# A change to a kernel

A Trainium2 kernel in Tile. Each change is traced through the code before it is run; then its result is given, and at the end why.

## The inputs

From the reference program:

~~~python
D_MODEL = 2048
BATCH = 1
SEQ = 256
DEPTH = 1
N_SUB = 3
D_FF = 5632
POOL_WINDOWS = (2, 4, 8, 16)
POOL_GROUPS = len(POOL_WINDOWS)
POOL_GROUP_W = D_MODEL // 8
POOL_W = POOL_GROUPS * POOL_GROUP_W
HEAD_DIM = 64
N_HEADS = 16
N_KV_HEADS = 2
GQA_GROUP = N_HEADS // N_KV_HEADS
WINDOW = 128
BLK = 128
NUM_BUCKETS = 32
MAX_EXACT = NUM_BUCKETS // 2
REL_MAX_DIST = 128
EPS = 1e-6
NEG_INF = -1e30
IN_SPLITS = (POOL_W, N_HEADS * HEAD_DIM, N_KV_HEADS * HEAD_DIM, N_KV_HEADS * HEAD_DIM, D_MODEL, D_MODEL)
IN_W = sum(IN_SPLITS)
kernel_name = "hybrid_pool_swa_gated_macaron_block"
_drawn_inputs = setup_inputs
def setup_inputs(seed: int = 0) -> dict:
    key = jax.random.key(seed)
    ks = jax.random.split(key, 24)
    L = DEPTH
    def dense(k, shape, fan_in):
        return jax.random.normal(k, shape, jnp.float32) * (fan_in ** -0.5)
    def gain(k, shape, s=0.05):
        return 1.0 + s * jax.random.normal(k, shape, jnp.float32)
    return {
        "x": jax.random.normal(ks[0], (BATCH, SEQ, D_MODEL), jnp.float32),
        "c": jax.random.normal(ks[1], (BATCH, D_MODEL), jnp.float32),
        "w_ada": dense(ks[2], (L, D_MODEL, 3 * N_SUB * D_MODEL), D_MODEL),
        "b_ada": 0.02 * jax.random.normal(ks[3], (L, 3 * N_SUB * D_MODEL), jnp.float32),
        "g_ffn1": gain(ks[4], (L, D_MODEL)),
        "w_ffn1_gu": dense(ks[5], (L, D_MODEL, 2 * D_FF), D_MODEL),
        "w_ffn1_down": dense(ks[6], (L, D_FF, D_MODEL), D_FF),
        "g_mix": gain(ks[7], (L, D_MODEL)),
        "w_in": dense(ks[8], (L, D_MODEL, IN_W), D_MODEL),
        "pool_mix": dense(ks[9], (L, POOL_GROUPS, POOL_GROUP_W, POOL_GROUP_W), POOL_GROUP_W),
        "pool_scale": gain(ks[10], (L, POOL_W), 0.1),
        "w_pool_up": dense(ks[11], (L, POOL_W, D_MODEL), POOL_W),
        "q_gain": gain(ks[12], (L, HEAD_DIM)),
        "k_gain": gain(ks[13], (L, HEAD_DIM)),
        "sinks": jax.random.normal(ks[14], (L, N_HEADS), jnp.float32),
        "rel_bias": 0.5 * jax.random.normal(ks[15], (NUM_BUCKETS, N_HEADS), jnp.float32),
        "w_attn_up": dense(ks[16], (L, N_HEADS * HEAD_DIM, D_MODEL), N_HEADS * HEAD_DIM),
        "w_o": dense(ks[17], (L, D_MODEL, D_MODEL), D_MODEL),
        "g_ffn2": gain(ks[18], (L, D_MODEL)),
        "w_ffn2_gu": dense(ks[19], (L, D_MODEL, 2 * D_FF), D_MODEL),
        "w_ffn2_down": dense(ks[20], (L, D_FF, D_MODEL), D_FF),
    }
def setup_inputs(seed=0):
    import zlib
    import numpy as np
    out = dict(_drawn_inputs(seed))
    spreads = {}
    factors = {'g_ffn1': 2.735,
     'g_mix': 3.112,
     'q_gain': 8.0,
     'k_gain': 8.0,
     'sinks': 21.376,
     'g_ffn2': 3.079}
    for name, (base, spread) in spreads.items():
        noise = np.random.default_rng([zlib.crc32(name.encode()), seed]).standard_normal(out[name].shape)
        drawn = base * np.exp(spread * noise) if base else spread * noise
        out[name] = __import__('jax').numpy.asarray(drawn.astype(out[name].dtype))
    for name, factor in factors.items():
        out[name] = (out[name] * factor).astype(out[name].dtype)
    return out
~~~

## The kernel

This version passes the check below.

~~~python
from contextlib import ExitStack
import concourse.bass as bass
import concourse.tile as tile
from concourse import mybir
from concourse._compat import with_exitstack
from concourse.masks import make_identity
F32 = mybir.dt.float32
F32R = mybir.dt.float32r
BF16 = mybir.dt.bfloat16
AF = mybir.ActivationFunctionType
ALU = mybir.AluOpType
AX = mybir.AxisListType
P = 128
D = 2048
S = 256
T = S // P
DFF = 5632
KD = D // P
KF = DFF // P
NH, NKV, HD = 16, 2, 64
POOL_WINDOWS = (2, 4, 8, 16)
PW = 1024
GW = 256
EPS = 1e-6
NEG = -1e30
CW = 512
SW = 1024
NB = 32
TOE = 384
RAW = 6
T2 = 3
TAIL = 4
NS = 6
@with_exitstack
def trunk_layer(ctx, tc, x, c, w_ada, b_ada, g_ffn1, w_ffn1_gu, w_ffn1_down, g_mix, w_in,
                pool_mix, pool_scale, w_pool_up, q_gain, k_gain, sinks, rel_bias, w_attn_up,
                w_o, g_ffn2, w_ffn2_gu, w_ffn2_down, pool_w, onehot, out):
    nc = tc.nc
    pool = lambda name, bufs=1, **kw: ctx.enter_context(tc.tile_pool(name=name, bufs=bufs, **kw))
    const = pool("const")
    sb = pool("sb")
    ps = pool("ps", space=bass.MemoryType.PSUM)
    dram = pool("dram", space=bass.MemoryType.DRAM)
    uid = [0]
    def nm(s):
        uid[0] += 1
        return f"{s}_{uid[0]}"
    def t_(shape, tag, bufs=1, dt=F32):
        return sb.tile(list(shape), dt, tag=tag, bufs=bufs, name=nm(tag))
    cur, rr = [0], [0]
    def bank_at(i, shape):
        return ps.tile(list(shape), F32, tag=f"bank{i}", name=nm("bank"))
    def bank(shape=(P, CW)):
        rr[0] = (rr[0] + 1) % 4
        return bank_at((1 - cur[0]) * 4 + rr[0], shape)
    ident = const.tile([P, P], F32, name="ident")
    make_identity(nc, ident)
    ones_f = const.tile([P, P], F32, name="ones_f")
    nc.gpsimd.memset(ones_f, 1.0)
    ones = const.tile([P, P], F32R, name="ones")
    nc.vector.tensor_copy(ones, ones_f)
    c_row = t_([KD, P], "t2", T2)
    nc.sync.dma_start(c_row, c[0].rearrange("(k p) -> k p", p=P))
    cb = bank((P, KD))
    nc.tensor.transpose(cb, c_row, ident[:KD, :KD])
    cs = const.tile([P, KD], F32, name="cs")
    nc.scalar.activation(cs, cb, AF.Silu)
    ada_v = w_ada[0].rearrange("(k p) n -> p k n", p=P)
    mcol = const.tile([P, 9, KD], F32, name="mcol")
    gates = {}
    def acc_sum(b, a):
        w = a.shape[1]
        hi = t_([P, w], "t2", T2, F32R)
        lo = t_([P, w], "t2", T2, F32R)
        nc.scalar.copy(hi, a)
        nc.vector.tensor_tensor(lo, a, hi.bitcast(F32), ALU.subtract)
        nc.tensor.matmul(b, ones, hi, start=True, stop=False)
        nc.tensor.matmul(b, ones, lo, start=False, stop=True)
    def mod_col(j, b, c0):
        k, n = c0 // P, b.shape[1] // P
        d = t_([P, n, P], "t2", T2)
        nc.vector.tensor_tensor(d, b.rearrange("p (a q) -> p a q", a=n),
                                ident.unsqueeze(1).to_broadcast([P, n, P]), ALU.mult)
        m = mcol[:, j, k:k + n]
        nc.vector.tensor_reduce(m, d, AX.X, ALU.add)
        i, o = j // 3, j % 3
        bc = bcol[:, (2 * i + o) * KD + k:(2 * i + o) * KD + k + n]
        if o == 0:
            nc.vector.tensor_tensor(m, m, bc, ALU.add)
        else:
            nc.vector.scalar_tensor_tensor(out=m, in0=m, scalar=1.0, in1=bc, op0=ALU.add, op1=ALU.add)
            nc.vector.tensor_tensor(m, m, gcol[:, i * KD + k:i * KD + k + n], ALU.mult)
    def ada_item(j, c0, i, a):
        if i == 0:
            a.append(t_([P, SW], "acc", 2))
            if j % 3 == 2:
                nc.gpsimd.memset(a[0], 0.0)
                nc.sync.dma_start(a[0][0:1, :], b_ada[0:1, j * D + c0:j * D + c0 + SW])
        raw = t_([P, 2, SW], "raw", RAW)
        nc.sync.dma_start(raw, ada_v[:, 2 * i:2 * i + 2, j * D + c0:j * D + c0 + SW])
        for k in range(2):
            sc = cs[:, 2 * i + k:2 * i + k + 1]
            if i == k == 0 and j % 3 != 2:
                nc.vector.tensor_scalar_mul(a[0], raw[:, k, :], sc)
            else:
                nc.vector.scalar_tensor_tensor(out=a[0], in0=raw[:, k, :], scalar=sc, in1=a[0],
                                               op0=ALU.mult, op1=ALU.add)
        if i < 7:
            return
        for o in range(0, SW, CW):
            b = bank()
            acc_sum(b, a[0][:, o:o + CW])
            if j % 3 == 2:
                if j not in gates:
                    gates[j] = t_([P, D], "gate", 1)
                nc.scalar.activation(gates[j][:, c0 + o:c0 + o + CW], b, AF.Copy, scale=1.0 if j == 5 else 0.5)
            else:
                mod_col(j, b, c0 + o)
    side, sidec = [], [0, 0]
    def ada_side(js, rate):
        sidec[:] = [0, rate]
        for j, c0 in js:
            a = []
            side.extend(lambda j=j, c0=c0, i=i, a=a: ada_item(j, c0, i, a) for i in range(8))
    def flush():
        while side:
            side.pop(0)()
    class Set:
        def __init__(self, w, nk, cols, stat, flip=True):
            self.w, self.nk, self.stat = w, nk, stat
            c0, cw = self.cols = cols
            self.chunks = [(o, min(CW, cw - o)) for o in range(0, cw, CW)]
            if flip:
                cur[0] = 1 - cur[0]
            self.banks = [[bank_at(cur[0] * 4 + 2 * t + i, (P, w)) for i, (_, w) in enumerate(self.chunks)]
                          for t in range(T)]
        def load(self, k0, n):
            c0, cw = self.cols
            raw = t_([P, n, cw], "raw", RAW)
            nc.sync.dma_start(raw, self.w[k0 * P:(k0 + n) * P, c0:c0 + cw].rearrange("(k p) n -> p k n", p=P))
            return raw
        def prep(self, k, raw_k, extra=False, fine=False):
            c0, cw = self.cols
            if extra:
                wx = t_([P, 2, cw], "sg", 1, F32R)
                wh, wl = wx[:, 0, :], wx[:, 1, :]
            else:
                wh = t_([P, cw], "wh", 3, F32R)
                wl = t_([P, cw], "wl", 3, F32R)
            nc.scalar.copy(wh, raw_k)
            step = CW if fine else cw
            for o in range(0, cw, step):
                e = slice(o, o + step)
                nc.vector.tensor_tensor(wl[:, e], raw_k[:, e], wh[:, e].bitcast(F32), ALU.subtract)
            return k, wh, wl, self.stat(k)
        def mm(self, item, t, chunks=None, k0=0, k1=None):
            k, wh, wl, (hi, lo) = item
            first, last = k == k0, k == (self.nk if k1 is None else k1) - 1
            sl = slice(t * P, (t + 1) * P)
            ch = [(i, slice(*self.chunks[i])) for i in range(len(self.chunks))]
            ch = [(i, slice(o.start, o.start + o.stop)) for i, o in ch if chunks is None or i in chunks]
            for i, o in ch:
                nc.tensor.matmul(self.banks[t][i], hi[:, sl], wh[:, o], start=first, stop=False)
            for i, o in ch:
                nc.tensor.matmul(self.banks[t][i], lo[:, sl], wh[:, o], start=False, stop=False)
            for i, o in ch:
                nc.tensor.matmul(self.banks[t][i], hi[:, sl], wl[:, o], start=False, stop=last)
        def step(self, k, raw_k, k0=0, k1=None):
            item = self.prep(k, raw_k)
            for t in range(T):
                self.mm(item, t, None, k0, k1)
    def run(s, hooks=None, k0=0, k1=None):
        grp = min(2 * SW // s.cols[1], 4)
        k1 = s.nk if k1 is None else k1
        for ka in range(k0, k1, grp):
            n = min(grp, k1 - ka)
            raw = s.load(ka, n)
            for k in range(n):
                s.step(ka + k, raw[:, k, :])
                if hooks and (ka + k) in hooks:
                    hooks[ka + k]()
            sidec[0] += sidec[1]
            while side and sidec[0] >= 1:
                sidec[0] -= 1
                side.pop(0)()
        return s.banks
    def pair_T(src, f0, dst_fn):
        b = bank()
        for f in range(2):
            for t in range(T):
                nc.tensor.transpose(b[:, (2 * f + t) * P:(2 * f + t + 1) * P], src(t, f0 + f), ident)
        dst_fn(f0, b)
    ssq = const.tile([P, T, 5], F32, name="ssq")
    nc.gpsimd.memset(ssq, 2 * EPS)
    st = const.tile([P, 8, T], F32, name="st")
    def sumsq(t, n):
        junk = t_([P, CW], "junk", 1, BF16)
        nc.scalar.activation(junk, x_sb[:, t, n * CW:(n + 1) * CW], AF.Square, scale=(D / 2) ** -0.5,
                             accum_out=ssq[:, t, n:n + 1])
    def rsqrt2(v2, s0, r0, a):
        nc.scalar.activation(s0, v2, AF.Sqrt, scale=0.5)
        nc.vector.reciprocal(r0, s0)
        if v2.shape[1] == 1:
            nc.vector.scalar_tensor_tensor(out=a, in0=v2, scalar=r0, in1=r0, op0=ALU.mult, op1=ALU.mult)
        else:
            nc.vector.tensor_tensor(a, r0, r0, ALU.mult)
            nc.vector.tensor_tensor(a, a, v2, ALU.mult)
        nc.vector.tensor_scalar(a, a, -0.25, 1.5, ALU.mult, ALU.add)
    def rstd(t):
        v2, s0, r0, a = (st[:, i, t:t + 1] for i in range(4))
        nc.vector.tensor_reduce(v2, ssq[:, t, :], AX.X, ALU.add)
        rsqrt2(v2, s0, r0, a)
    def scaled(n, t):
        xn = t_([P, CW], "t2", T2)
        nc.vector.tensor_scalar(xn, x_sb[:, t, n * CW:(n + 1) * CW], st[:, 2, t:t + 1], st[:, 3, t:t + 1],
                                ALU.mult, ALU.mult)
        return xn
    def h_T(xn):
        b = bank()
        for f in range(4):
            nc.tensor.transpose(b[:, f * P:(f + 1) * P], xn[:, f * P:(f + 1) * P], ident)
        return b
    def h_mod(b, n, t, jb, hh, hl, fine=False, fs=range(4)):
        h = t_([P, 4, P], "t2", T2)
        ks = [(f, 4 * n + f) for f in fs]
        d = lambda k, w: (slice(None), slice(k, k + w), slice(t * P, (t + 1) * P))
        for f, k in ks:
            g_, b_, src = mcol[:, jb + 1, k:k + 1], mcol[:, jb, k:k + 1], b[:, f * P:(f + 1) * P]
            if fine and t == 0 and f % 2 == 0:
                nc.vector.tensor_scalar(h[:, f, :], src, g_, b_, ALU.mult, ALU.add)
            else:
                nc.scalar.activation(h[:, f, :], src, AF.Identity, scale=g_, bias=b_)
            if fine:
                nc.scalar.copy(hh[d(k, 1)], h[:, f:f + 1, :])
                nc.vector.tensor_tensor(hl[d(k, 1)], h[:, f:f + 1, :], hh[d(k, 1)].bitcast(F32), ALU.subtract)
        if not fine:
            e = d(4 * n, 4)
            nc.scalar.copy(hh[e], h)
            nc.vector.tensor_tensor(hl[e], h, hh[e].bitcast(F32), ALU.subtract)
    def h_tok(n, t, jb, hh, hl):
        h_mod(h_T(scaled(n, t)), n, t, jb, hh, hl)
    def new_h():
        return t_([P, KD, S], "hh", 1, F32R), t_([P, KD, S], "hl", 1, F32R)
    def split_stat(src, kept=None):
        cache = {}
        def halves(hi, lo, k, n):
            nc.scalar.copy(hi, src[:, k:k + n, :])
            nc.vector.tensor_tensor(lo, src[:, k:k + n, :], hi.bitcast(F32), ALU.subtract)
            return hi, lo
        def stat(k):
            ka = k - k % 2
            c = cache if kept is None or not 4 <= k < 4 + KD else kept[2]
            if ka not in c:
                n = min(2, src.shape[1] - ka)
                if c is cache:
                    hl_ = [t_([P, 2, S], tag, 2, F32R)[:, :n, :] for tag in ("sh", "sl")]
                else:
                    hl_ = [a[:, ka - 4:ka - 2, :] for a in kept[:2]]
                c[ka] = halves(*hl_, ka, n)
            hi, lo = c[ka]
            return hi[:, k - ka, :], lo[:, k - ka, :]
        return stat
    def residual(banks, c0, jgate, after, toks=range(T), chunks=range(2)):
        for t in toks:
            for i in chunks:
                cs_ = slice(c0 + i * CW, c0 + (i + 1) * CW)
                y = t_([P, CW], "t2", T2)
                nc.vector.tensor_tensor(y, banks[t][i], gates[jgate][:, cs_], ALU.mult)
                nc.vector.tensor_tensor(x_sb[:, t, cs_], x_sb[:, t, cs_], y, ALU.add)
                after(t, (c0 + i * CW) // CW)
    def sqrt_table():
        nc.scalar.activation(st[:, 6, 0:1], ssq[:, 1, 1:2], AF.Sqrt)
    def tail(s, c0, jgate, after):
        items = []
        for ka in range(s.nk - TAIL, s.nk, 2):
            raw = s.load(ka, 2)
            for k in range(2):
                items.append(s.prep(ka + k, raw[:, k, :], extra=len(items) == TAIL - 1, fine=True))
        for i in range(2):
            for it in items:
                s.mm(it, 0, (i,))
        residual(s.banks, c0, jgate, after, (0,))
        yield
        for i in range(2):
            for it in items:
                s.mm(it, 1, (i,))
        residual(s.banks, c0, jgate, after, (1,), (0,))
        yield
        residual(s.banks, c0, jgate, after, (1,), (1,))
    def transition(s, c0, jgate, jb, nxt):
        tl = tail(s, c0, jgate, sumsq)
        next(tl)
        rstd(0)
        xn = scaled(0, 0)
        next(tl)
        hh, hl = new_h()
        h_mod(h_T(xn), 0, 0, jb, hh, hl, True)
        n = nxt(lambda k: (hh[:, k, :], hl[:, k, :]))
        items = []
        for ka in range(0, TAIL, 2):
            raw = n.load(ka, 2)
            for k in range(2):
                items.append(n.prep(ka + k, raw[:, k, :], extra=len(items) == TAIL - 1, fine=True))
            if ka == 0:
                next(tl, None)
                rstd(1)
                xn = scaled(0, 1)
        for it in items:
            n.mm(it, 0)
        h_mod(h_T(xn), 0, 1, jb, hh, hl, True)
        for t in range(T):
            h_tok(1, t, jb, hh, hl)
        for it in items:
            n.mm(it, 1)
        ht = lambda m: (lambda: [h_tok(m, t, jb, hh, hl) for t in range(T)])
        run(n, {4: ht(2), 8: ht(3)}, TAIL)
        return n.banks, hh, hl
    def store_T(src, f0, n, actT):
        def dst(f, b):
            k = f0 // P + f
            nc.scalar.copy(actT[:, k:k + 2, :].rearrange("p a b -> p (a b)"), b)
        return [lambda f=f: pair_T(lambda t, f: src[:, t, f * P:(f + 1) * P], f, dst) for f in range(0, n // P, 2)]
    def silu_to(sg, g):
        for t in range(T):
            for i in range(len(g[0])):
                nc.scalar.activation(sg[:, t, i * CW:(i + 1) * CW], g[t][i], AF.Silu)
    def times(sg, u):
        for t in range(T):
            for i in range(len(u[0])):
                a = sg[:, t, i * CW:(i + 1) * CW]
                nc.vector.tensor_tensor(a, u[t][i], a, ALU.mult)
    def hook(fs):
        return {3: lambda: [f() for f in fs]} if fs else None
    def ffn(w_gu, w_down, hh, hl, actT, f0, pend, sg, g, jgate, after):
        stat = lambda k: (hh[:, k, :], hl[:, k, :])
        while f0 < DFF:
            fw = min(SW, DFF - f0)
            if sg is None:
                if g is None:
                    g = run(Set(w_gu, KD, (f0, fw), stat), hook(pend))
                    pend = []
                sg = t_([P, T, fw], "sg", 1)
                silu_to(sg, g)
                g = None
            times(sg, run(Set(w_gu, KD, (DFF + f0, fw), stat), hook(pend)))
            pend = store_T(sg, f0, fw, actT)
            sg = None
            f0 += fw
        kept = (*new_h(), {})
        s = Set(w_down, KF, (0, SW), split_stat(actT, kept))
        b = run(s, hook(pend))
        residual(b, 0, jgate, after)
        if jgate == 2:
            sqrt_table()
        s = Set(w_down, KF, (SW, SW), split_stat(actT, kept))
        run(s, None, 0, KF - TAIL)
        flush()
        return s
    x_sb = const.tile([P, T, D], F32, name="x_sb")
    def ada_block(c0, w, shared):
        acc, banks = [], []
        nk = SW // w
        def f(k0):
            raw = t_([P, nk, 2, w], "raw", RAW)
            for j in (1, 0):
                nc.sync.dma_start(raw[:, :, j, :], ada_v[:, k0:k0 + nk, j * D + c0:j * D + c0 + w])
            if k0 == 0:
                banks.extend(bank((P, w)) for _ in range(2))
                acc.append(t_([P, 2, w], "acc", 2))
            for kk in range(k0, k0 + nk):
                sc, r = cs[:, kk:kk + 1], raw[:, kk - k0]
                if shared and kk % 2 == 0:
                    for j in range(2):
                        nc.tensor.matmul(banks[j], sc.to_broadcast([P, P]), r[:, j, :], start=kk == 0, stop=False)
                elif kk == (1 if shared else 0):
                    nc.vector.tensor_scalar_mul(acc[0], r, sc)
                else:
                    nc.vector.scalar_tensor_tensor(out=acc[0], in0=r, scalar=sc, in1=acc[0],
                                                   op0=ALU.mult, op1=ALU.add)
            if k0 + nk == KD:
                for j in (1, 0):
                    nc.tensor.matmul(banks[j], ones_f, acc[0][:, j, :], start=not shared, stop=True)
                    mod_col(j, banks[j], c0)
        return [lambda k0=k0: f(k0) for k0 in range(0, KD, nk)]
    nc.sync.dma_start(x_sb, x[0].rearrange("(t p) d -> p t d", p=P))
    KG, KB = 3 * KD + PW // P, 6 * KD
    gcol = const.tile([P, KG], F32, name="gcol")
    bcol = const.tile([P, KB], F32, name="bcol")
    grow = t_([KG, P], "t2", T2)
    for i, g in enumerate((g_ffn1, g_mix, g_ffn2, pool_scale)):
        n = g.shape[1] // P
        nc.sync.dma_start(grow[i * KD:i * KD + n, :], g[0].rearrange("(k p) -> k p", p=P))
    brow = t_([KB, P], "t2", T2)
    for i in range(3):
        nc.sync.dma_start(brow[2 * KD * i:2 * KD * (i + 1), :],
                          b_ada[0, 3 * i * D:(3 * i + 2) * D].rearrange("(k p) -> k p", p=P))
    for col, row in ((gcol, grow), (bcol, brow)):
        n = row.shape[0]
        b = bank((P, n))
        nc.tensor.transpose(b, row, ident[:n, :n])
        nc.vector.tensor_copy(col, b)
    psc = gcol[:, 3 * KD:]
    for t in range(T):
        for n in range(4):
            sumsq(t, n)
        rstd(t)
    for f in ada_block(0, 256, True):
        f()
    hh, hl = new_h()
    hstat = lambda k: (hh[:, k, :], hl[:, k, :])
    actT = t_([P, KF, S], "big", 1)
    part = [actT[:, a:a + 8, :].rearrange("p a b -> p (a b)").rearrange("p (t n) -> p t n", t=T)
            for a in (20, 28, 36, 12, None, 4)[:NS] if a]
    part.insert(4, t_([P, T, SW], "sg", 1))
    cols = [(i // 2 * SW + i % 2 * DFF, SW) for i in range(NS)]
    xT = [h_T(scaled(0, t)) for t in range(T)]
    for t in range(T):
        h_mod(xT[t], 0, t, 0, hh, hl, True, (0, 1))
    for n in range(4):
        nxt = ada_block((n + 1) * CW, CW, False) if n < 3 else []
        for i in range(NS):
            s = Set(w_ffn1_gu[0], KD, cols[i], hstat)
            for q in range(2):
                k0 = 4 * n + 2 * q
                if n == i == 0 and q == 1:
                    for f in ada_block(256, 256, True):
                        f()
                    for t in range(T):
                        h_mod(xT[t], 0, t, 0, hh, hl, True, (2, 3))
                raw = s.load(k0, 2)
                for k in range(2):
                    s.step(k0 + k, raw[:, k, :], 4 * n, 4 * n + 4)
                if n < 3 and 2 * i + q == (9 if n == 0 else 8):
                    for t in range(T):
                        h_tok(n + 1, t, 0, hh, hl)
                if nxt and 2 * i + q >= (1 if n == 0 else 0):
                    nxt.pop(0)()
            for t in range(T):
                for c_ in range(2):
                    a = part[i][:, t, c_ * CW:(c_ + 1) * CW]
                    b = s.banks[t][c_]
                    if n == 0:
                        nc.scalar.copy(a, b)
                    else:
                        nc.vector.tensor_tensor(a, b, a, ALU.add)
                    if n == 3 and i % 2 == 0:
                        nc.scalar.activation(a, a, AF.Silu)
                    if n == 3 and i % 2 == 1:
                        g = part[i - 1][:, t, c_ * CW:(c_ + 1) * CW]
                        nc.vector.tensor_tensor(g, a, g, ALU.mult)
    pend = sum((store_T(part[2 * i], i * SW, SW, actT) for i in range(NS // 2)), [])
    ada_side([(j, c) for j in (2, 4, 3) for c in (0, SW)] + [(7, 0)], 0.82)
    s = ffn(w_ffn1_gu[0], w_ffn1_down[0], hh, hl, actT, NS // 2 * SW, pend, part[4] if NS == 5 else None, None, 2, sumsq)
    WI = w_in[0]
    QO, KO, UO, GA, GB = PW, PW + NH * HD, 0, PW + NH * HD + 2 * NKV * HD, PW + NH * HD + 2 * NKV * HD + D
    rel = const.tile([NB + 1, NH], F32, name="rel")
    nc.gpsimd.memset(rel[NB:NB + 1, :], NEG)
    nc.sync.dma_start(rel[0:NB, :], rel_bias)
    oh = t_([NB + 1, TOE], "t2", T2)
    nc.sync.dma_start(oh, onehot)
    toe = dram.tile([NH, TOE], F32, name="toe")
    def toeplitz():
        bt = bank((P, TOE))
        nc.tensor.matmul(bt[:NH, :], rel, oh, start=True, stop=True)
        rt = t_([NH, TOE], "t2", T2)
        nc.vector.tensor_copy(rt, bt[:NH, :])
        nc.sync.dma_start(toe, rt)
    toeplitz()
    sink = const.tile([P, NH], F32, name="sink")
    nc.sync.dma_start(sink, sinks[0:1, :].to_broadcast([P, NH]))
    gq = const.tile([P, 2], F32, name="gq")
    for hf in range(2):
        nc.sync.dma_start(gq[hf * HD:(hf + 1) * HD, 0:1], q_gain[0].rearrange("(p o) -> p o", o=1))
        nc.sync.dma_start(gq[hf * HD:(hf + 1) * HD, 1:2], k_gain[0].rearrange("(p o) -> p o", o=1))
    nc.vector.tensor_scalar_mul(gq[:, 0:1], gq[:, 0:1], HD ** -0.5)
    flip = const.tile([P, P], F32, name="flip")
    nc.gpsimd.memset(flip, 0.0)
    nc.gpsimd.affine_select(out=flip, in_=flip, compare_op=ALU.not_equal, fill=1.0, base=-(P - 1),
                            pattern=[[1, P]], channel_multiplier=1)
    def carve(o, *shape):
        n = 1
        for s_ in shape:
            n *= s_
        assert o + n <= KF * S
        a = big[:, o:o + n]
        if len(shape) == 2:
            return a.rearrange("p (a b) -> p a b", b=shape[1])
        return a.rearrange("p (a b c) -> p a b c", b=shape[1], c=shape[2])
    def evac(banks, dst):
        for t in range(T):
            for i, b in enumerate(banks[t]):
                w = b.shape[1]
                nc.scalar.copy(dst[:, t, i * CW:i * CW + w], b)
    b, hh, hl = transition(s, SW, 2, 3, lambda stat: Set(WI, KD, (QO, PW), stat, flip=False))
    big = t_([P, KF * S], "big", 1)
    q_sb = carve(0, T, PW)
    mixT = carve(0, 8, S)
    attnT = carve(2048, 8, S)
    u_sb = carve(4096, T, PW)
    kv_sb = carve(6144, T, 256)
    qT = carve(6656, 8, S)
    kT = carve(8704, NKV, S)
    vR = carve(9216, T, P)
    lg = carve(9472, 4, TOE)
    poolw = carve(9472, 4, TOE)
    sa_ = carve(4096, T, SW)
    mT = carve(6144, KD, S)
    nc.sync.dma_start(poolw, pool_w.rearrange("g p n -> p g n"))
    ada_side([(j, c) for j in (5, 6) for c in (0, SW)] + [(7, SW)], 0.56)
    evac(b, q_sb)
    evac(run(Set(WI, KD, (KO, 256), hstat)), kv_sb)
    NQK = NH + NKV
    qs = const.tile([P, 6, T, NQK], F32, name="qs")
    def qk_norm():
        for t in range(T):
            for o, src, h0, nh in ((0, q_sb, 0, 8), (CW, q_sb, 8, 8), (0, kv_sb, NH, NKV)):
                w = nh * HD
                sq = t_([P, w], "t2", T2)
                nc.vector.tensor_tensor(sq, src[:, t, o:o + w], src[:, t, o:o + w], ALU.mult)
                nc.vector.tensor_reduce(qs[:, 0, t, h0:h0 + nh], sq.rearrange("p (h d) -> p h d", d=HD), AX.X, ALU.add)
        nc.vector.tensor_scalar(qs[:, 1], qs[:, 0], 2.0 / HD, 2 * EPS, ALU.mult, ALU.add)
        rsqrt2(qs[:, 1], qs[:, 2], qs[:, 3], qs[:, 4])
        nc.vector.tensor_tensor(qs[:, 5], qs[:, 3], qs[:, 4], ALU.mult)
        for t in range(T):
            q3 = q_sb[:, t, :].rearrange("p (h d) -> p h d", d=HD)
            nc.vector.tensor_tensor(q3, q3, qs[:, 5, t, 0:NH].unsqueeze(2).to_broadcast([P, NH, HD]), ALU.mult)
            k3 = kv_sb[:, t, 0:P].rearrange("p (h d) -> p h d", d=HD)
            nc.vector.tensor_tensor(k3, k3, qs[:, 5, t, NH:NQK].unsqueeze(2).to_broadcast([P, NKV, HD]), ALU.mult)
        for a in range(0, 8, 2):
            def dst(f0, b):
                nc.scalar.activation(qT[:, f0:f0 + 2, :].rearrange("p a b -> p (a b)"), b, AF.Copy, scale=gq[:, 0:1])
            pair_T(lambda t, f: q_sb[:, t, f * P:(f + 1) * P], a, dst)
        b = bank()
        for kv in range(NKV):
            for t in range(T):
                o = kv * S + (T - 1 - t) * P
                kd = t_([P, 2, HD], "t2", T2)
                for r in range(2):
                    nc.vector.tensor_copy(kd[:, r, :], kv_sb[:, t, kv * HD:(kv + 1) * HD])
                nc.tensor.matmul(b[:, o:o + P], kd.rearrange("p a b -> p (a b)"), flip, start=True, stop=True)
        nc.scalar.activation(kT.rearrange("p a b -> p (a b)"), b, AF.Copy, scale=gq[:, 1:2])
        b = bank((P, S))
        for t in range(T):
            nc.tensor.matmul(b[:, t * P:(t + 1) * P], flip, kv_sb[:, t, P:2 * P], start=True, stop=True)
        nc.scalar.copy(vR.rearrange("p a b -> p (a b)"), b)
    HB = 4
    am = const.tile([P, 8, 2, HB], F32, name="am")
    def heads(h0):
        l, kv = lg, h0 // 8
        bias = [t_([P, 2, S], "sh", 2) for _ in range(2)]
        for i in range(2):
            nc.sync.dma_start(bias[i], bass.AP(tensor=toe[:].tensor, offset=toe[:].offset + (h0 + 2 * i) * TOE,
                                               ap=[[1, P], [TOE, 2], [1, S]]))
        for i in range(HB):
            h = h0 + i
            r = slice((h % 2) * HD, (h % 2 + 1) * HD)
            b = bank((P, TOE))
            nc.tensor.matmul(b[:, 0:S], qT[r, h // 2, P:2 * P], kT[r, kv, :], start=True, stop=True)
            nc.tensor.matmul(b[:, S:TOE], qT[r, h // 2, 0:P], kT[r, kv, P:2 * P], start=True, stop=True)
            nc.vector.tensor_tensor(l[:, i, 0:S], b[:, 0:S], bias[i // 2][:, i % 2, :], ALU.add)
            nc.vector.tensor_tensor(l[:, i, S:TOE], b[:, S:TOE], bias[i // 2][:, i % 2, 0:P], ALU.add)
        m, ng, sm, es, rc, dn = (am[:, i] for i in range(6))
        for blk, (a, e) in enumerate(((0, S), (S, TOE))):
            nc.vector.tensor_reduce(m[:, blk, :], l[:, :, a:e], AX.X, ALU.max)
            nc.vector.tensor_tensor(m[:, blk, :], m[:, blk, :], sink[:, h0:h0 + HB], ALU.max)
            nc.vector.tensor_tensor(es[:, blk, :], sink[:, h0:h0 + HB], m[:, blk, :], ALU.subtract)
        nc.vector.tensor_scalar_mul(ng, m, -1.0)
        nc.scalar.activation(es, es, AF.Exp)
        for i in range(HB):
            for blk, (a, e) in enumerate(((0, S), (S, TOE))):
                nc.scalar.activation(l[:, i, a:e], l[:, i, a:e], AF.Exp, bias=ng[:, blk, i:i + 1],
                                     accum_out=sm[:, blk, i:i + 1])
        nc.vector.tensor_tensor(dn, sm, es, ALU.add)
        nc.vector.reciprocal(rc, dn)
        for i in range(HB):
            for blk, (a, e) in enumerate(((0, S), (S, TOE))):
                nc.vector.tensor_scalar_mul(l[:, i, a:e], l[:, i, a:e], rc[:, blk, i:i + 1])
    def heads_out(h0):
        l, kv = lg, h0 // 8
        pT = t_([P, 3, HB, P], "sg", 1)
        for i in range(HB):
            b = bank((P, TOE))
            for g in range(3):
                nc.tensor.transpose(b[:, g * P:(g + 1) * P], l[:, i, g * P:(g + 1) * P], ident)
            nc.scalar.copy(pT[:, :, i, :], b.rearrange("p (g q) -> p g q", g=3))
        b1 = bank((P, 2, P))
        b0 = bank((P, 2, P))
        for hf in range(2):
            r = slice(hf * HD, (hf + 1) * HD)
            vs = slice(kv * HD, (kv + 1) * HD)
            nc.tensor.matmul(b1[r], vR[:, 1, vs], pT[:, 0, hf::2, :], start=True, stop=False)
            nc.tensor.matmul(b1[r], vR[:, 0, vs], pT[:, 1, hf::2, :], start=False, stop=True)
            nc.tensor.matmul(b0[r], vR[:, 0, vs], pT[:, 2, hf::2, :], start=True, stop=True)
        a = h0 // 2
        nc.vector.tensor_copy(attnT[:, a:a + 2, P:2 * P], b1)
        nc.vector.tensor_copy(attnT[:, a:a + 2, 0:P], b0)
    def pooling():
        pT_ = t_([P, 8, S], "sg", 1)
        for a in range(0, 8, 2):
            b = bank((P, 2, S))
            g = a // 2
            for f in range(2):
                lhs = lambda t: u_sb[:, t, (a + f) * P:(a + f + 1) * P]
                nc.tensor.matmul(b[:, f, :], lhs(0), poolw[:, g, 0:S], start=True, stop=False)
                nc.tensor.matmul(b[:, f, P:S], lhs(1), poolw[:, g, S:TOE], start=False, stop=True)
            nc.vector.tensor_copy(pT_[:, a:a + 2, :], b)
        pm = t_([P, 8, GW], "raw", RAW)
        nc.sync.dma_start(pm, pool_mix[0].rearrange("g (k p) d -> p (g k) d", p=P))
        for g in range(4):
            for dd in range(2):
                b = bank((P, S))
                for k in range(2):
                    nc.tensor.matmul(b, pm[:, 2 * g + k, dd * P:(dd + 1) * P], pT_[:, 2 * g + k, :],
                                     start=k == 0, stop=k == 1)
                a = 2 * g + dd
                nc.scalar.activation(mixT[:, a, :], b, AF.Copy, scale=psc[:, a:a + 1])
    evac(run(Set(WI, KD, (UO, PW), hstat), {6: qk_norm}), u_sb)
    def sig(banks, s):
        for t in range(T):
            for i in range(2):
                nc.scalar.activation(s[:, t, i * CW:(i + 1) * CW], banks[t][i], AF.Sigmoid)
        return s
    H = lambda f, h0: (lambda: f(h0))
    hk = {1: pooling, 3: H(heads, 0), 9: lambda: (heads_out(0), heads(4)), 15: H(heads_out, 4)}
    hk2 = {1: H(heads, 8), 7: lambda: (heads_out(8), heads(12)), 13: H(heads_out, 12)}
    for half_ in range(2):
        c0 = half_ * SW
        sa = sig(run(Set(WI, KD, (GA + c0, SW), hstat), hk), sa_)
        yp = run(Set(w_pool_up[0], 8, (c0, SW), split_stat(mixT)))
        for t in range(T):
            for i in range(2):
                a = sa[:, t, i * CW:(i + 1) * CW]
                nc.vector.tensor_tensor(a, yp[t][i], a, ALU.mult)
        sgb = sig(run(Set(WI, KD, (GB + c0, SW), hstat), hk2 if half_ == 0 else None), t_([P, T, SW], "sg", 1))
        ya = run(Set(w_attn_up[0], 8, (c0, SW), split_stat(attnT)))
        for t in range(T):
            for i in range(2):
                a = sgb[:, t, i * CW:(i + 1) * CW]
                nc.vector.tensor_tensor(a, ya[t][i], a, ALU.mult)
                nc.vector.tensor_tensor(a, a, sa[:, t, i * CW:(i + 1) * CW], ALU.add)
        def tr(sgb=sgb, half_=half_):
            def dst(f, b):
                k = half_ * 8 + f
                nc.scalar.copy(mT[:, k:k + 2, :].rearrange("p a b -> p (a b)"), b)
            for f in range(0, 8, 2):
                pair_T(lambda t, f: sgb[:, t, f * P:(f + 1) * P], f, dst)
        hk = {3: tr}
    residual(run(Set(w_o[0], KD, (0, SW), split_stat(mT)), hk), 0, 5, sumsq)
    sqrt_table()
    s = Set(w_o[0], KD, (SW, SW), split_stat(mT))
    run(s, None, 0, KD - TAIL)
    flush()
    ov = out[0].rearrange("(t p) d -> p t d", p=P)
    def store(t, n):
        nc.sync.dma_start(ov[:, t, n * CW:(n + 1) * CW], x_sb[:, t, n * CW:(n + 1) * CW])
    g, hh, hl = transition(s, SW, 5, 6, lambda stat: Set(w_ffn2_gu[0], KD, (0, SW), stat, flip=False))
    ada_side([(8, 0), (8, SW)], 0.15)
    actT = t_([P, KF, S], "big", 1)
    s = ffn(w_ffn2_gu[0], w_ffn2_down[0], hh, hl, actT, 0, [], None, g, 8, store)
    for _ in tail(s, SW, 8, store):
        pass
_INS = ['x', 'c', 'w_ada', 'b_ada', 'g_ffn1', 'w_ffn1_gu', 'w_ffn1_down', 'g_mix', 'w_in', 'pool_mix',
        'pool_scale', 'w_pool_up', 'q_gain', 'k_gain', 'sinks', 'rel_bias', 'w_attn_up', 'w_o',
        'g_ffn2', 'w_ffn2_gu', 'w_ffn2_down']
_OUTS = [((1, S, D), 'float32')]
def _shape_constants():
    import numpy as np
    pw = np.zeros((4, P, TOE), np.float32)
    for g, w in enumerate(POOL_WINDOWS):
        full = np.zeros((S, S), np.float64)
        for t in range(S):
            lo = max(t + 1 - w, 0)
            full[lo:t + 1, t] = 1.0 / min(t + 1, w)
            full[t, t] -= 1.0
        pw[g, :, 0:S] = full[0:P]
        pw[g, :, S:] = full[P:, P:]
    n = np.arange(TOE) - (P - 1)
    nf = np.maximum(n, 1).astype(np.float32)
    ex = NB // 2
    large = ex + (np.log(nf / ex) / np.log(128 / ex) * (NB - ex)).astype(np.int32)
    bucket = np.where(n < ex, n, np.minimum(large, NB - 1))
    oh = np.zeros((NB + 1, TOE), np.float32)
    for a in range(TOE):
        oh[bucket[a] if 0 <= n[a] < 128 else NB, a] = 1.0
    return pw, oh
def kernel(**inputs):
    import numpy as _np
    import concourse.bacc as _bacc
    import concourse.tile as _tile
    from concourse import mybir as _mybir
    from concourse.bass_utils import run_bass_kernel_spmd as _run
    nc = _bacc.Bacc("TRN2", target_bir_lowering=False, num_devices=1)
    arrays, args = {}, []
    for name in _INS:
        a = _np.ascontiguousarray(inputs[name])
        arrays[f"in_{name}_dram"] = a
        args.append(nc.dram_tensor(f"in_{name}_dram", a.shape, _mybir.dt.from_np(a.dtype), kind="ExternalInput").ap())
    for name, a in zip(("pool_w", "onehot"), _shape_constants()):
        arrays[f"const_{name}_dram"] = a
        args.append(nc.dram_tensor(f"const_{name}_dram", a.shape, _mybir.dt.from_np(a.dtype), kind="ExternalInput").ap())
    for i, (shape, dtype) in enumerate(_OUTS):
        dt = _mybir.dt.from_np(_np.dtype(dtype))
        args.append(nc.dram_tensor(f"out_{i}_dram", shape, dt, kind="ExternalOutput").ap())
    with _tile.TileContext(nc) as tc:
        trunk_layer(tc, *args)
    r = _run(nc, [arrays], core_ids=[0])
    return r.results[0]["out_0_dram"]
~~~

## The check

Each version is built for the chip and then run in the instruction-level simulator with its race detector on. The run must end, and the outputs must be finite and agree with the reference within bounds. A version can fail by a data race, a semaphore race, a deadlock, NaN or inf, wrong values, a read of memory that it has not written, or a refusal by the build. The simulator fills memory that was never written with NaN and refuses most reads of bytes that still belong to an earlier tile. Tile gives a tile its slot at its first write; tiles of one tag take their slots in the order in which the code first writes them, while other ready work may be reordered; a deadlock over slots is found when the kernel is built.

## Change 1, to the kernel above

~~~diff
--- before.py
+++ after.py
@@ -30,7 +30,7 @@
 RAW = 6
 T2 = 3
 TAIL = 4
-NS = 6
+NS = 7
 @with_exitstack
 def trunk_layer(ctx, tc, x, c, w_ada, b_ada, g_ffn1, w_ffn1_gu, w_ffn1_down, g_mix, w_in,
                 pool_mix, pool_scale, w_pool_up, q_gain, k_gain, sinks, rel_bias, w_attn_up,
@@ -59,12 +59,12 @@
     nc.gpsimd.memset(ones_f, 1.0)
     ones = const.tile([P, P], F32R, name="ones")
     nc.vector.tensor_copy(ones, ones_f)
-    c_row = t_([KD, P], "t2", T2)
-    nc.sync.dma_start(c_row, c[0].rearrange("(k p) -> k p", p=P))
-    cb = bank((P, KD))
-    nc.tensor.transpose(cb, c_row, ident[:KD, :KD])
+    x_sb = const.tile([P, T, D], F32, name="x_sb")
+    KG, KB = 3 * KD + PW // P, 6 * KD
+    gcol = const.tile([P, KG], F32, name="gcol")
+    bcol = const.tile([P, KB], F32, name="bcol")
+    psc = gcol[:, 3 * KD:]
     cs = const.tile([P, KD], F32, name="cs")
-    nc.scalar.activation(cs, cb, AF.Silu)
     ada_v = w_ada[0].rearrange("(k p) n -> p k n", p=P)
     mcol = const.tile([P, 9, KD], F32, name="mcol")
     gates = {}
@@ -126,11 +126,15 @@
         while side:
             side.pop(0)()
     class Set:
-        def __init__(self, w, nk, cols, stat, flip=True):
+        def __init__(self, w, nk, cols, stat, flip=True, late=False):
             self.w, self.nk, self.stat = w, nk, stat
             c0, cw = self.cols = cols
             self.chunks = [(o, min(CW, cw - o)) for o in range(0, cw, CW)]
-            if flip:
+            self.flip, self.banks = flip, None
+            if not late:
+                self.take()
+        def take(self):
+            if self.flip:
                 cur[0] = 1 - cur[0]
             self.banks = [[bank_at(cur[0] * 4 + 2 * t + i, (P, w)) for i, (_, w) in enumerate(self.chunks)]
                           for t in range(T)]
@@ -155,6 +159,8 @@
             return k, wh, wl, self.stat(k)
         def mm(self, item, t, chunks=None, k0=0, k1=None):
             k, wh, wl, (hi, lo) = item
+            if self.banks is None:
+                self.take()
             first, last = k == k0, k == (self.nk if k1 is None else k1) - 1
             sl = slice(t * P, (t + 1) * P)
             ch = [(i, slice(*self.chunks[i])) for i in range(len(self.chunks))]
@@ -356,101 +362,207 @@
         run(s, None, 0, KF - TAIL)
         flush()
         return s
-    x_sb = const.tile([P, T, D], F32, name="x_sb")
-    def ada_block(c0, w, shared):
-        acc, banks = [], []
-        nk = SW // w
-        def f(k0):
-            raw = t_([P, nk, 2, w], "raw", RAW)
-            for j in (1, 0):
-                nc.sync.dma_start(raw[:, :, j, :], ada_v[:, k0:k0 + nk, j * D + c0:j * D + c0 + w])
-            if k0 == 0:
-                banks.extend(bank((P, w)) for _ in range(2))
-                acc.append(t_([P, 2, w], "acc", 2))
-            for kk in range(k0, k0 + nk):
-                sc, r = cs[:, kk:kk + 1], raw[:, kk - k0]
-                if shared and kk % 2 == 0:
-                    for j in range(2):
-                        nc.tensor.matmul(banks[j], sc.to_broadcast([P, P]), r[:, j, :], start=kk == 0, stop=False)
-                elif kk == (1 if shared else 0):
-                    nc.vector.tensor_scalar_mul(acc[0], r, sc)
-                else:
-                    nc.vector.scalar_tensor_tensor(out=acc[0], in0=r, scalar=sc, in1=acc[0],
-                                                   op0=ALU.mult, op1=ALU.add)
-            if k0 + nk == KD:
-                for j in (1, 0):
-                    nc.tensor.matmul(banks[j], ones_f, acc[0][:, j, :], start=not shared, stop=True)
-                    mod_col(j, banks[j], c0)
-        return [lambda k0=k0: f(k0) for k0 in range(0, KD, nk)]
-    nc.sync.dma_start(x_sb, x[0].rearrange("(t p) d -> p t d", p=P))
-    KG, KB = 3 * KD + PW // P, 6 * KD
-    gcol = const.tile([P, KG], F32, name="gcol")
-    bcol = const.tile([P, KB], F32, name="bcol")
+    order = tc.manual_schedule()
+    order.__enter__()
+    c_row = t_([KD, P], "t2", T2)
+    nc.sync.dma_start(c_row, c[0].rearrange("(k p) -> k p", p=P))
+    for t in range(T):
+        nc.sync.dma_start(x_sb[:, t, :], x[0, t * P:(t + 1) * P, :])
     grow = t_([KG, P], "t2", T2)
     for i, g in enumerate((g_ffn1, g_mix, g_ffn2, pool_scale)):
         n = g.shape[1] // P
-        nc.sync.dma_start(grow[i * KD:i * KD + n, :], g[0].rearrange("(k p) -> k p", p=P))
+        nc.gpsimd.dma_start(grow[i * KD:i * KD + n, :], g[0].rearrange("(k p) -> k p", p=P))
     brow = t_([KB, P], "t2", T2)
     for i in range(3):
-        nc.sync.dma_start(brow[2 * KD * i:2 * KD * (i + 1), :],
-                          b_ada[0, 3 * i * D:(3 * i + 2) * D].rearrange("(k p) -> k p", p=P))
-    for col, row in ((gcol, grow), (bcol, brow)):
-        n = row.shape[0]
-        b = bank((P, n))
-        nc.tensor.transpose(b, row, ident[:n, :n])
-        nc.vector.tensor_copy(col, b)
-    psc = gcol[:, 3 * KD:]
-    for t in range(T):
-        for n in range(4):
-            sumsq(t, n)
-        rstd(t)
-    for f in ada_block(0, 256, True):
-        f()
+        nc.gpsimd.dma_start(brow[2 * KD * i:2 * KD * (i + 1), :],
+                            b_ada[0, 3 * i * D:(3 * i + 2) * D].rearrange("(k p) -> k p", p=P))
+    def ada_load(c0, w, k0):
+        nk = SW // w
+        raw = t_([P, nk, 2, w], "raw", RAW)
+        for j in (1, 0):
+            nc.sync.dma_start(raw[:, :, j, :], ada_v[:, k0:k0 + nk, j * D + c0:j * D + c0 + w])
+        return raw
+    def ada_acc(acc, r, kk, first):
+        sc = cs[:, kk:kk + 1]
+        if first:
+            nc.vector.tensor_scalar_mul(acc, r, sc)
+        else:
+            nc.vector.scalar_tensor_tensor(out=acc, in0=r, scalar=sc, in1=acc, op0=ALU.mult, op1=ALU.add)
+    def ada_col(k, n, j, sums):
+        m = mcol[:, j, k:k + n]
+        if j == 0:
+            nc.vector.tensor_tensor(m, sums, bcol[:, k:k + n], ALU.add)
+        else:
+            nc.vector.scalar_tensor_tensor(out=m, in0=sums, scalar=1.0, in1=bcol[:, KD + k:KD + k + n],
+                                           op0=ALU.add, op1=ALU.add)
+            nc.vector.tensor_tensor(m, m, gcol[:, k:k + n], ALU.mult)
+    def x_T(k, b):
+        xn = t_([P, T, 2 * P], "t2", T2)
+        for t in range(T):
+            nc.scalar.activation(xn[:, t, :], x_sb[:, t, k * P:(k + 2) * P], AF.Copy, scale=st[:, 4, t:t + 1])
+        for f in range(2):
+            for t in range(T):
+                nc.tensor.transpose(b[:, f, t * P:(t + 1) * P], xn[:, t, f * P:(f + 1) * P], ident)
+        return b
+    def h_pair(b, k):
+        h = t_([P, 2, S], "t2", T2)
+        for f in range(2):
+            nc.scalar.activation(h[:, f, :], b[:, f, :], AF.Identity, scale=mcol[:, 1, k + f:k + f + 1],
+                                 bias=mcol[:, 0, k + f:k + f + 1])
+        nc.scalar.copy(hh[:, k:k + 2, :], h)
+        nc.vector.tensor_tensor(hl[:, k:k + 2, :], h, hh[:, k:k + 2, :].bitcast(F32), ALU.subtract)
+    actT = t_([P, KF, S], "big", 1)
+    region = lambda a: actT[:, a:a + 8, :].rearrange("p a b -> p (a b)").rearrange("p (t n) -> p t n", t=T)
+    part = [region(a) for a in (0, 24, 8, 32, 16)] + [t_([P, T, SW], "gate", 1), t_([P, T, SW], "sg", 1)]
+    cols = [(i // 2 * SW + (0 if i % 2 or i == NS - 1 else DFF), SW) for i in range(NS)]
+    xT_sb = actT[:, 40:44, :]
     hh, hl = new_h()
     hstat = lambda k: (hh[:, k, :], hl[:, k, :])
-    actT = t_([P, KF, S], "big", 1)
-    part = [actT[:, a:a + 8, :].rearrange("p a b -> p (a b)").rearrange("p (t n) -> p t n", t=T)
-            for a in (20, 28, 36, 12, None, 4)[:NS] if a]
-    part.insert(4, t_([P, T, SW], "sg", 1))
-    cols = [(i // 2 * SW + i % 2 * DFF, SW) for i in range(NS)]
-    xT = [h_T(scaled(0, t)) for t in range(T)]
-    for t in range(T):
-        h_mod(xT[t], 0, t, 0, hh, hl, True, (0, 1))
-    for n in range(4):
-        nxt = ada_block((n + 1) * CW, CW, False) if n < 3 else []
-        for i in range(NS):
-            s = Set(w_ffn1_gu[0], KD, cols[i], hstat)
-            for q in range(2):
-                k0 = 4 * n + 2 * q
-                if n == i == 0 and q == 1:
-                    for f in ada_block(256, 256, True):
-                        f()
-                    for t in range(T):
-                        h_mod(xT[t], 0, t, 0, hh, hl, True, (2, 3))
-                raw = s.load(k0, 2)
-                for k in range(2):
-                    s.step(k0 + k, raw[:, k, :], 4 * n, 4 * n + 4)
-                if n < 3 and 2 * i + q == (9 if n == 0 else 8):
-                    for t in range(T):
-                        h_tok(n + 1, t, 0, hh, hl)
-                if nxt and 2 * i + q >= (1 if n == 0 else 0):
-                    nxt.pop(0)()
-            for t in range(T):
-                for c_ in range(2):
-                    a = part[i][:, t, c_ * CW:(c_ + 1) * CW]
-                    b = s.banks[t][c_]
-                    if n == 0:
-                        nc.scalar.copy(a, b)
+    segs = [(i, 0, 2) for i in range(6)] + [(6, 0, 6)] + [(i, 2, 6) for i in (5, 4, 3, 2, 1)] + [(0, 2, 10)]
+    segs += [(i, 6, 10) for i in range(1, 6)] + [(6, 6, KD)] + [(i, 10, KD) for i in (5, 4, 3, 2, 1, 0)]
+    pairs = [(n, ka) for n, (i, k0, k1) in enumerate(segs) for ka in range(k0, k1, 2)]
+    sets, raws, items = {}, {}, {}
+    def load(p, split=False):
+        n, ka = pairs[p]
+        if n not in sets:
+            sets[n] = Set(w_ffn1_gu[0], KD, cols[segs[n][0]], hstat, late=True)
+        c0, cw = sets[n].cols
+        raws[p] = raw = t_([P, 2, cw], "raw", RAW)
+        src = w_ffn1_gu[0][ka * P:(ka + 2) * P, c0:c0 + cw].rearrange("(k p) n -> p k n", p=P)
+        for k in range(2) if split else [slice(0, 2)]:
+            nc.sync.dma_start(raw[:, k], src[:, k])
+    def prep(p, k):
+        n, ka = pairs[p]
+        items[p, k] = sets[n].prep(ka + k, raws[p][:, k, :])
+    def mm(p, k):
+        n, ka = pairs[p]
+        for t in range(T):
+            sets[n].mm(items[p, k], t, None, segs[n][1], segs[n][2])
+    def evac(p):
+        n, ka = pairs[p]
+        i, k0, k1 = segs[n]
+        if ka + 2 < k1:
+            return
+        for t in range(T):
+            for c_ in range(2):
+                e = slice(c_ * CW, (c_ + 1) * CW)
+                a, b = part[i][:, t, e], sets[n].banks[t][c_]
+                if k0 == 0:
+                    nc.scalar.copy(a, b)
+                else:
+                    nc.vector.tensor_tensor(a, b, a, ALU.add)
+                if k1 == KD:
+                    if i % 2 or i == NS - 1:
+                        nc.scalar.activation(a, a, AF.Silu)
                     else:
-                        nc.vector.tensor_tensor(a, b, a, ALU.add)
-                    if n == 3 and i % 2 == 0:
-                        nc.scalar.activation(a, a, AF.Silu)
-                    if n == 3 and i % 2 == 1:
-                        g = part[i - 1][:, t, c_ * CW:(c_ + 1) * CW]
+                        g = part[i + 1][:, t, e]
                         nc.vector.tensor_tensor(g, a, g, ALU.mult)
-    pend = sum((store_T(part[2 * i], i * SW, SW, actT) for i in range(NS // 2)), [])
+    braw = [ada_load(0, 2 * P, k0) for k0 in (0, 4, 8, 12)]
+    load(0, True)
+    cb = bank_at(4, (P, KD))
+    nc.tensor.transpose(cb, c_row, ident[:KD, :KD])
+    nc.scalar.activation(cs, cb, AF.Silu)
+    bsum = [[bank_at(2 * j + a, (P, 1)) for a in range(2)] for j in range(2)]
+    acc0 = t_([P, 2, 2 * P], "acc", 2)
+    def first_pe(kk, j):
+        for a in range(2):
+            nc.tensor.matmul(bsum[j][a], braw[kk // 4][:, kk % 4, j, a * P:(a + 1) * P], cs[:, kk:kk + 1],
+                             start=kk == 0, stop=False)
+    for k0 in range(0, KD, 4):
+        r = braw[k0 // 4]
+        if k0 < 12:
+            for kk in (k0, k0 + 2):
+                for j in (1, 0):
+                    first_pe(kk, j)
+                ada_acc(acc0, r[:, kk - k0 + 1], kk + 1, kk == 0)
+        else:
+            for j in (1, 0):
+                for kk in (k0, k0 + 2):
+                    ada_acc(acc0[:, j], r[:, kk - k0 + 1, j], kk + 1, False)
+                    first_pe(kk, j)
+                for a in range(2):
+                    nc.tensor.matmul(bsum[j][a], acc0[:, j, a * P:(a + 1) * P], ones_f[:, 0:1], start=False, stop=True)
+                for a in range(2):
+                    ada_col(a, 1, j, bsum[j][a])
+        if k0 < 8:
+            t = k0 // 4
+            for n in range(4):
+                sumsq(t, n)
+            rstd(t)
+            nc.vector.tensor_tensor(st[:, 4, t:t + 1], st[:, 2, t:t + 1], st[:, 3, t:t + 1], ALU.mult)
+        if k0 == 4:
+            for col, row in ((gcol, grow), (bcol, brow)):
+                n = row.shape[0]
+                b = bank_at(4, (P, n))
+                nc.tensor.transpose(b, row, ident[:n, :n])
+                nc.vector.tensor_copy(col, b)
+        if k0 == 8:
+            b0 = x_T(0, bank_at(5, (P, 2, S)))
+            for k in (2, 4):
+                b = x_T(k, bank_at(5 + k // 2, (P, 2, S)))
+                nc.scalar.copy(xT_sb[:, k - 2:k, :], b)
+            load(1)
+            prep(0, 0)
+            prep(0, 1)
+    h = t_([P, 2, S], "t2", T2)
+    for f in range(2):
+        nc.scalar.activation(h[:, f, :], b0[:, f, :], AF.Identity, scale=mcol[:, 1, f:f + 1], bias=mcol[:, 0, f:f + 1])
+        nc.scalar.copy(hh[:, f, :], h[:, f, :])
+        nc.vector.tensor_tensor(hl[:, f, :], h[:, f, :], hh[:, f, :].bitcast(F32), ALU.subtract)
+    blocks = [(2, 2, (0, 1, 2, 3), 5), (4, 2, (4, 5, 6, 6), 7), (6, 4, (8, 9, 10, 11, 12, 13, 15, 16), 18),
+              (10, 4, (17, 19, 20, 21, 22, 24, 25, 26), 28), (14, 2, (28, 30, 31, 32), 35)]
+    pieces, ends, accs, araw = {}, {}, {}, {}
+    for k, n, at, e in blocks:
+        for i, s_ in enumerate(at):
+            pieces.setdefault(s_, []).append((k, n, i))
+        ends[e] = (k, n)
+    def piece_load(k, n, i):
+        araw[k, i] = ada_load(k * P, n * P, i * (SW // (n * P)))
+    def piece(k, n, i):
+        if i == 0:
+            accs[k] = t_([P, 2, n * P], "acc", 2)
+        nk = SW // (n * P)
+        for kk in range(nk):
+            ada_acc(accs[k], araw[k, i][:, kk], i * nk + kk, i + kk == 0)
+    def block_end(k, n):
+        b = bank((P, 2, n))
+        for j in (1, 0):
+            for a in range(n):
+                nc.tensor.matmul(b[:, j, a:a + 1], accs[k][:, j, a * P:(a + 1) * P], ones_f[:, 0:1],
+                                 start=True, stop=True)
+            ada_col(k, n, j, b[:, j, :])
+        for q in range(k, k + n, 2):
+            h_pair(xT_sb[:, q - 2:q, :] if q < 6 else x_T(q, bank((P, 2, S))), q)
+    def turn(p):
+        return store_T(part[2 * p + 1], p * SW, SW, actT)
+    small = {}
+    for s_, fs in ((45, turn(2)), (51, turn(1))):
+        for i, f in enumerate(fs):
+            small.setdefault(s_ + i, []).append(f)
+    for q in pieces.get(0, ()):
+        piece_load(*q)
+    for p in range(len(pairs)):
+        if p + 2 < len(pairs):
+            load(p + 2)
+        for q in pieces.get(p + 1, ()):
+            piece_load(*q)
+        if p + 1 < len(pairs):
+            prep(p + 1, 0)
+        mm(p, 0)
+        if p in ends:
+            block_end(*ends[p])
+        for f in small.get(p, ()):
+            f()
+        if p + 1 < len(pairs):
+            prep(p + 1, 1)
+        mm(p, 1)
+        for q in pieces.get(p, ()):
+            piece(*q)
+        evac(p)
+    pend = turn(0)
+    order.__exit__(None, None, None)
     ada_side([(j, c) for j in (2, 4, 3) for c in (0, SW)] + [(7, 0)], 0.82)
-    s = ffn(w_ffn1_gu[0], w_ffn1_down[0], hh, hl, actT, NS // 2 * SW, pend, part[4] if NS == 5 else None, None, 2, sumsq)
+    s = ffn(w_ffn1_gu[0], w_ffn1_down[0], hh, hl, actT, NS // 2 * SW, pend, part[NS - 1], None, 2, sumsq)
     WI = w_in[0]
     QO, KO, UO, GA, GB = PW, PW + NH * HD, 0, PW + NH * HD + 2 * NKV * HD, PW + NH * HD + 2 * NKV * HD + D
     rel = const.tile([NB + 1, NH], F32, name="rel")
~~~

### Trace

1. Hunks in order.
   - `NS = 7`.
   - The `c_row`/`cb` load moves later. `x_sb`, `gcol`, `bcol`, `psc` move earlier.
   - `Set` gains `late` and `take()`, so bank tags can be claimed at the first `mm`.
   - The opening stage is rewritten under `tc.manual_schedule()`. It touches tags t2, raw, acc, wh, wl, gate, sg, big, hh and hl, banks 0 to 7, `st[:, 4]`, and `xT_sb` in `actT[:, 40:44]`.
   - `ffn` receives `part[NS - 1]` as `sg`.

2. Early names. `psc = gcol[:, 3 * KD:]` is only a view; `gcol` is written by `nc.vector.tensor_copy(col, b)` at `k0 == 4`, before `ada_col` and long before `pooling`. `cs` is written after the `cb` transpose and before `first_pe`. `x_sb` is loaded as two token halves, and `x[0, t*P:(t+1)*P, :]` matches the old `(t p)` split. All written before read.

3. Does tag t2 (3 slots) stall? `c_row`, `grow`, `brow` fill it. The fourth first write is `xn` in `x_T` at `k0 == 8`. By then `cb` has consumed `c_row`, and the `k0 == 4` loop has consumed the other two. `sumsq` uses junk and `rstd` uses `st`, so none is taken between. Each `xn` and `h` is [P, 512] F32 at most, the old maximum. No later-in-order release is needed.

4. Does raw (6 slots) stall? Four `braw`, `load(0)` and `load(1)` make six. The seventh is the piece for step 0, after all `braw` reads. In the loop at p = 5: `raws[6]`, `raws[7]`, piece 5 and the two pieces of step 6 are live; that is five, since `prep(5, 1)` ran at p = 4. At p = 6 there are `raws[7]`, `raws[8]` and the two pieces. At p = 27 one piece is fetched for 28. Never above six, and every release comes from an instruction earlier in the written order.

5. acc (2 slots). `acc0` ends before the loop. `accs[2]` spans 0 to 5, `accs[4]` 4 to 7, `accs[6]` 8 to 18, `accs[10]` 17 to 28, `accs[14]` 28 to 35. At p = 28 `block_end` for 10 precedes `piece` for 14. At most two live. For wh/wl (3 slots): before `mm(p, 0)` the live items are (p,0), (p,1), (p+1,0); the fourth, (p+1,1), follows `mm(p, 0)`, which frees (p,0). It fits.

6. PSUM. `bsum` holds banks 0 to 3, one accumulation group each; `cb` and the row transposes take bank 4; `x_T` takes 5, 6, 7. The first `take()` sets `cur[0]` to 1, so banks 4 to 7 are claimed at `mm(0, 0)`, after `h` has read `b0` and the copies have read 6 and 7. Thereafter `bank()` draws from the other half, whose previous Set was drained by `evac` before the new take. At p = 18 `block_end` uses the half evacuated at p = 16; `mm(19, 0)` reclaims it after. No circular wait.

7. Accumulation flags. The Trainium skill's PSUM page says a first matmul clears bits over its whole bank on the written quadrants. In `bsum` each group has its own bank: `start=kk == 0`, even kk through 14, then `acc0` with `stop=True`. In `block_end` several `start=True, stop=True` columns share a bank, but none accumulates, so cleared bits lose no data. DVE reading j = 1 while PE writes j = 0 in that bank would be a collision, but the accesses are to one tile, whose same-bank pairs from two engines are serialised by Tile.

8. Is the modulation sum complete? Block 0: even kk through PE, odd kk through `acc0`: 1 and 3 at `k0 = 0`, up to 13 and 15 at `k0 = 12`, per j. The matmul with the weights as stationary and `cs[:, kk:kk+1]` moving gives columns on partitions, as `mcol` wants. `bcol[:, k]` and `bcol[:, KD + k]` match shift and scale for i = 0, and `gcol[:, k]` is `g_ffn1`. Other blocks: n = 2 gives nk = 4 and four pieces; n = 4 gives nk = 2 and eight. All 16 kk are covered. Only one operand of each `ada_col` DVE instruction is in PSUM.

9. Are `hh`/`hl` ready for each pair? Pairs 0 to 5 use k 0, 1. Pairs 6, 7, 8 use ka 0, 2, 4; k = 2 is made at p = 5 and k = 4 in `block_end` at p = 7. Pairs 9 to 18 use 2 to 5. Pairs 19 to 22 use 2, 4, 6, 8; k 6 to 9 come at p = 18. Pairs 33 to 37 use 6 to 14; 10 to 13 come at 28, 14 and 15 at 35, before `mm(37, 0)`. `prep` only makes views through `hstat`. Each is written first.

10. Do the segments sum right? Part 0: (0,2),(2,10),(10,16). Parts 1 to 5: (0,2),(2,6),(6,10),(10,16). Part 6: (0,6),(6,16). `k0 == 0` copies and the others add. Odd parts and part 6 use gate columns; even parts use `DFF`. The final order 5,4,3,2,1,0 applies Silu to the odd part before the even one multiplies it into `part[i + 1]`.

11. Does a transpose overwrite live data? `turn(2)` at 45 to 48 writes k 16 to 23, which is part 4, last read at 43. `turn(1)` at 51 to 54 writes 8 to 15, part 2, last read at 49. `turn(0)` writes 0 to 7 in the `ffn` hook, after pair 55. The next block's transposes write 24 to 31 only after that hook has read part 1. `xT_sb` at 40 to 43 is outside every part and is read by p = 7. No overlap in live time.

12. gate and sg. `part[5]` is [P, 2, 1024], the same 8 KiB as `gates[2]`, whose first write is queued in `ada_side` after `turn(2)` has read it. `part[6]` lives on as `sg`; `ffn` with f0 = 3072 multiplies it by the up columns `DFF + 3072`. Before the gate is needed, 54 groups at 0.82 pop about 44 items, while j = 2 needs 16. Closed.

13. Scale: `st[:, 4]` is the product of `st[:, 2]` and `st[:, 3]`, set at k0 = 0 and 4; `x_T` first reads it at 8. `st` has 8 rows, and row 4 is otherwise unused. Name reuse (`evac`, `h`, `b`) rebinds only after the old calls.

14. Weighing. `tc.manual_schedule()` is not described in the printed lines; if it keeps the written order with ordinary dependency tracking, steps 3 to 6 show no slot cycle. The riskiest new access is the claim of banks 4 to 7 while `b0` waits in bank 5; it is closed by `take()` running only inside `mm(0, 0)`, after `h`. Deadlock would be the likeliest residue. The forecast is a pass.

Verdict before the run: it passes the check (chance of passing: 83 in 100).

### Result

The version passed the check. It also gave the right result on a Trainium2 chip.

## Why change 1 passed

A near version deadlocked:

~~~text
DeadlockException: Deadlock detected!
Tile bank_108_537 (needed by I-538, InstMatmult from kernel.py::525) is waiting for a slot of tag 'bank1' of pool 'ps' (bufs=1); all of that tag's slots are held by bank_83_415.
Tile raw_121_620 (needed by I-621, InstDMACopy from kernel.py::427) is waiting for a slot of tag 'raw' of pool 'sb' (bufs=6); all of that tag's slots are held by raw_103_513, raw_104_515, raw_105_518, raw_112_574, raw_96_467, raw_97_469.
Tile big_1192_6487 (needed by I-6488, InstDMACopy from kernel.py::614) is waiting for a slot of tag 'big' of pool 'sb' (bufs=1); all of that tag's slots are held by big_4_98.
[cut]
~~~

From that version to this one:

~~~diff
--- before.py
+++ after.py
@@ -127,9 +127,13 @@
             side.pop(0)()
     class Set:
-        def __init__(self, w, nk, cols, stat, flip=True):
+        def __init__(self, w, nk, cols, stat, flip=True, late=False):
             self.w, self.nk, self.stat = w, nk, stat
             c0, cw = self.cols = cols
             self.chunks = [(o, min(CW, cw - o)) for o in range(0, cw, CW)]
-            if flip:
+            self.flip, self.banks = flip, None
+            if not late:
+                self.take()
+        def take(self):
+            if self.flip:
                 cur[0] = 1 - cur[0]
             self.banks = [[bank_at(cur[0] * 4 + 2 * t + i, (P, w)) for i, (_, w) in enumerate(self.chunks)]
@@ -156,4 +160,6 @@
         def mm(self, item, t, chunks=None, k0=0, k1=None):
             k, wh, wl, (hi, lo) = item
+            if self.banks is None:
+                self.take()
             first, last = k == k0, k == (self.nk if k1 is None else k1) - 1
             sl = slice(t * P, (t + 1) * P)
@@ -420,5 +426,5 @@
         n, ka = pairs[p]
         if n not in sets:
-            sets[n] = Set(w_ffn1_gu[0], KD, cols[segs[n][0]], hstat)
+            sets[n] = Set(w_ffn1_gu[0], KD, cols[segs[n][0]], hstat, late=True)
         c0, cw = sets[n].cols
         raws[p] = raw = t_([P, 2, cw], "raw", RAW)
@@ -494,5 +500,5 @@
             b0 = x_T(0, bank_at(5, (P, 2, S)))
             for k in (2, 4):
-                b = x_T(k, bank_at(4 + k // 4 * 2 + 2 if k == 2 else 7, (P, 2, S)))
+                b = x_T(k, bank_at(5 + k // 2, (P, 2, S)))
                 nc.scalar.copy(xT_sb[:, k - 2:k, :], b)
             load(1)
~~~

The change could most easily have broken in `bank()`, which picks its half from `cur[0]` through `(1 - cur[0]) * 4 + rr[0]`, while `load(p + 2)` creates Sets ahead of the matmuls.

Here `late=True` leaves `cur[0]` alone until `if self.banks is None: self.take()`, at a Set's first matmul. At p = 5 `cur[0]` is then 0. Set 5 fills banks 0 to 3, and `block_end` makes one `bank()` call, which draws bank 5, drained by `evac(4)`.

The near version flipped `cur[0]` in the constructor. At p = 4 `load(6)` creates Set 6 and makes `cur[0]` 1. At p = 5 the first `bank()` call gives `bank1`, which `mm(5, 0)` has already written for Set 5. That slot is freed by `evac(5)`, which needs `mm(5, 1)`, written after `block_end`. With the written order kept, this is a cycle.

The message fits: a matmul waits for `bank1`, held by one earlier bank. The first number in a tile name is the count kept by `nm`. Counted through the code, 83 is bank 1 of Set 5 and 108 is the `bank()` call of `block_end` at p = 5. The `raw` and `big` waits are likely consequences. The rule comes from the check's text (a slot goes to a tile at its first write) and from the message. The changed `bank_at` index is inert: both forms give 6 and 7.

The trace in hindsight. Step 6 decided it: "`bank()` draws from the other half", with p = 18 recounted correctly, although the first trip at risk is p = 5.

Step 14 is false where it says the claim of banks 4 to 7 is "closed by `take()` running only inside `mm(0, 0)`". `take()` runs at the first `mm` of each late Set. It also claims no slot: the slot goes at the first write, which is `mm(0, 0)` with an early take too. What `take()` protects is the `cur[0]` that `bank()` reads.

Step 14 also left `tc.manual_schedule()` open. The pass settles that it builds without a slot cycle here; its exact rules remain unprinted.

To carry over. When Sets are created ahead of their matmuls under a fixed order, check every helper that reads shared state such as `cur[0]` between creation and first use, and replay which bank half it picks at the first such trip.
